# A change to a kernel

A Trainium2 kernel in raw Bass. Each change is traced through the code before it is run; then its result is given, and at the end why.

## The inputs

From the reference program:

~~~python
D_MODEL = 2048
BATCH = 1
SEQ = 256
DEPTH = 2
HEAD_DIM = 128
ATTN_WIDTH = D_MODEL // 2
N_Q_HEADS = ATTN_WIDTH // HEAD_DIM
N_KV_HEADS = max(1, N_Q_HEADS // 4)
GQA_GROUP = N_Q_HEADS // N_KV_HEADS
KV_WIDTH = N_KV_HEADS * HEAD_DIM
WINDOW = 128
BLOCK = 128
GMLP_WIDTH = D_MODEL - ATTN_WIDTH
GMLP_HEAD_DIM = 128
N_GMLP_HEADS = GMLP_WIDTH // GMLP_HEAD_DIM
CHUNK = 128
IN_WIDTH = ATTN_WIDTH + 2 * KV_WIDTH + 2 * GMLP_WIDTH
D_FF = 5632
CONV_WIDTH = 3
ROPE_THETA = 10000.0
EPS = 1e-6
MASK_VALUE = -1e30
DEPTH_2 = 1
CTX_LEN = 256
GRID_W = 64
N_MOD = 6
D_MIX = D_MODEL
HY_W = D_MIX // 2
HY_GROUPS = 8
HY_ORDER = 2
HY_PROJ = (HY_ORDER + 1) * HY_W
HY_CONV = 3
HY_POS_EMB = 33
HY_FILT_H = 64
HY_TARGET = 1e-2
HY_FAST = 0.3
HY_SLOW = 1.5
SSD_W = D_MIX - HY_W
SSD_HEADDIM = 64
SSD_HEADS = SSD_W // SSD_HEADDIM
SSD_GROUPS = 2
SSD_HPG = SSD_HEADS // SSD_GROUPS
SSD_STATE = 128
SSD_CONV = 3
SSD_CHUNK = 128
SSD_XBC = SSD_W + 2 * SSD_GROUPS * SSD_STATE
def setup_inputs(seed=0):
    out = dict(first_inputs(seed))
    for name, value in second_inputs(seed + 1).items():
        if name != "x":
            out[name + "_2"] = value
    return out
def setup_inputs(seed=0):
    import zlib
    import numpy as np
    out = dict(_drawn_inputs(seed))
    spreads = {}
    factors = {'norm1_g': 3.058,
     'q_norm_g': 8.0,
     'k_norm_g': 8.0,
     'sink': 8.0,
     'sgu_ln_g': 8.0,
     'sgu_ln_b': 8.0,
     'b_s': 7.067,
     'attn_out_g': 5.664,
     'sgu_out_g': 5.943,
     'norm2_g': 5.311,
     'conv_b': 8.0,
     'ctx_2': 6.403,
     'c_ctx_2': 8.0,
     'norm1_w_2': 11.172,
     'hy_conv_b_2': 37.171,
     'filt_freq_2': 2.672,
     'hy_norm_w_2': 56.856,
     'ssd_conv_b_2': 64.0,
     'ssd_d_2': 64.0,
     'ssd_norm_w_2': 56.0,
     'norm2_w_2': 11.215}
    for name, (base, spread) in spreads.items():
        noise = np.random.default_rng([zlib.crc32(name.encode()), seed]).standard_normal(out[name].shape)
        drawn = base * np.exp(spread * noise) if base else spread * noise
        out[name] = jnp.asarray(drawn.astype(out[name].dtype))
    for name, factor in factors.items():
        out[name] = (out[name] * factor).astype(out[name].dtype)
    return out
~~~

## The kernel

This version passes the check below. Parts that the changes do not touch are left out, as marked.

~~~python
import math
import numpy as np
D, TOK, TT, P = 2048, 256, 2, 128
KT = D // P
CH = 512
NS = 4
HD, NQ, NKV = 128, 8, 2
DFF = 5632
FT = DFF // P
NPAIR = DFF // CH
EPS = 1e-6
HYW = SSW = 1024
HY_EMB, HY_HID = 33, 64
NH, PH = 16, 64
# ... lines 15 to 43 left out
def program(nc, t, out):
# ... lines 45 to 49 left out
    ds = bass.ds
    base = [(nc.sbuf_base + 31) // 32 * 32]
    def sb(name, shape, dtype=F32, at=None):
        size = 4 * int(np.prod(shape[1:]))
        if at is None:
            at = base[0]
            base[0] = at + (size + 31) // 32 * 32
        return nc.alloc_sbuf_tensor_at(name, shape, dtype, offset=at), at
# ... lines 58 to 69 stand in the diff
    band, at_band = sb("band_sb", [P, TT, TOK])
    one, zero = sbt("one", [P, 1]), sbt("zero", [P, 1])
    table, at_table = sb("table", [P, 408])
    staged = sbt("staged", [P, 5, P])
    mod = sbt("mod", [P, 96, 2])
    b_ada = sbt("b_ada_sb", [P, 96])
    silu_c = sbt("silu_c", [P, 2, KT])
# ... lines 77 to 97 left out
    ss2, rstd2 = sbt("ss2", [P, 2, 16]), sbt("rstd2", [P, 2, 16])
    in_h, U = sb("in_h", [P, KT, TOK], F32R)
    in_l = sbt("in_l", [P, KT, TOK], F32R)
# ... lines 101 to 148 left out
    at = lambda kb: U + int(kb * 1024)
# ... lines 150 to 164 left out
    hy = [sbt(f"hy{i}", [P, TT, HYW], at=at(64 + 8 * i)) for i in range(3)]
    xs = [sbt(f"xs_{n}", [P, TT, SSW], at=at(88 + 8 * i)) for i, n in enumerate(("x", "ctx"))]
# ... lines 167 to 172 left out
    dt_raw, dt_abs, dt_exp, dt_w, dt_w2, dt_q, dt_relu, dt_v, dt_da, dt_cum, dt_wc = dtn
    xw = [sbt(f"xw{i}", [P, TT, SSW], at=at(72 + 8 * i)) for i in range(2)]
    xdt = [sbt(f"xdt{i}", [P, TT, SSW], at=at(32 + 8 * i)) for i in range(2)]
    off_t = [sbt(f"off_t{i}", [P, CH], at=at(60 + 2 * i)) for i in range(2)]
    dlh = [sbt(f"dlh{i}", [P, 2, 3 * P], at=at(3 * i)) for i in range(2)]
    decays = [sbt(f"decays{i}", [P, 2, 3 * P], at=at(6 + 3 * i)) for i in range(2)]
    cbm = sbt("cbm", [P, 2, 2, 3 * P], at=at(12))
    h_sum = sbt("h_sum", [P, TT, HYW], at=at(0))
    h_0 = sbt("h_0", [P, TT, HYW], at=at(8))
# ... lines 182 to 193 stand in the diff
    hdn = [sbt("hdn0", [HY_HID, TOK], at=at(86)), sbt("hdn1", [HY_HID, TOK], at=at(112))]
    feats = sbt("feats_sb", [HY_EMB, TOK], at=at(112))
    g_rows = [sbt(f"g_rows{i}", [P, D], at=at(96 + 8 * i)) for i in range(2)]
    g_diag = sbt("g_diag", [P, 4, P], at=at_junk2)
    hid_h = sbt("hid_h", [P, KT, TOK], F32R, at(32))
    hid_l = sbt("hid_l", [P, KT, TOK], F32R, at(48))
# ... lines 200 to 203 left out
    masks = sbt("masks_sb", [P, 5, P], at=at_cos)
# ... lines 205 to 207 left out
    ps = lambda n: nc.alloc_psum_tensor(n, [P, CH], F32)
    acc = [[ps(f"acc{p}{i}") for i in range(TT)] for p in range(2)]
    tb = [ps(f"turn{i}") for i in range(2)]
# ... lines 211 to 213 left out
    w_hi = [sem(f"w_hi{s}") for s in range(NS)]
    w_lo = [sem(f"w_lo{s}") for s in range(NS)]
    w_free = [sem(f"w_free{s}") for s in range(NS)]
    acc_free = [sem(f"acc_free{p}") for p in range(2)]
    t_full = [sem(f"t_full{b}") for b in range(2)]
    t_free = [sem(f"t_free{b}") for b in range(2)]
# ... lines 220 to 222 left out
    stat, rstd = sem("stat"), sem("rstd")
# ... lines 224 to 235 left out
    idft_in, fnorm_in, x_up = sem("idft_in"), sem("fnorm_in"), sem("x_up")
    decay_in, fw3_in = sem("decay_in"), sem("fw3_in")
    mt_used, y_done = sem("mt_used"), sem("y_done")
# ... lines 239 to 241 left out
    xw_s, dlh_s, mt_s = sem("xw_s"), sem("dlh_s"), sem("mt_s")
    side_full = [sem(f"side_full{b}") for b in range(2)]
    side_free = [sem(f"side_free{b}") for b in range(2)]
    gate2_s, ssd_sq, mix_s = sem("gate2_s"), sem("ssd_sq"), sem("mix_s")
    sin_arg, sin_s, filt_s, filtered = sem("sin_arg"), sem("sin_s"), sem("filt_s"), sem("filtered")
    yf_s, conv_s, gdiag_s = sem("yf_s"), sem("conv_s"), sem("gdiag_s")
# ... lines 248 to 255 left out
    UL = U_UP + 4 * NPAIR
# ... lines 257 to 267 left out
    def rows(w, r0, n, c0, width=CH):
        return w[ds(r0, n * P), ds(c0, width)].rearrange("(k p) n -> p k n", p=P)
# ... lines 270 to 274 left out
    def layer_rows(name, l, n):
        return t[name][ds(l, 1)].rearrange("o (r p) -> (o r) p", p=P)
    W_X, W_H, W_Z = 3 * HYW, 0, 3 * HYW + SSW + 512 + 32
    CHUNKS = [(W_X, 24, CH), (W_X + CH, 28, CH), (W_X + 2 * CH, 32, 256), (W_X + 3 * CH, None, 32)]
    CHUNKS += [(W_H + c * CH, 4 * c, 0) for c in range(6)] + [(W_Z + c * CH, None, 0) for c in range(2)]
    DT = 3
# ... lines 281 to 287 stand in the diff
        return [(FIRST[j] + i, q) for i, q in enumerate([0] if j == DT else range(4) if j < SHARED else (0, 1, None, 2, 3))]
    def ring(n, q=0):
        return n % NS, q * 8 + (R2 + n // NS)
    def numbered(names, first):
        return {n: (i % 2, first + i // 2) for i, n in enumerate(names)}
# ... lines 293 to 298 left out
    for n in list(range(3)) + list(HY_CH):
        streams = "xc" if n < 3 else "x"
# ... lines 301 to 307 left out
    UNITS = numbered(order, UL + 2)
# ... lines 309 to 337 left out
    w_in_b, w_out_b = t["w_in_2"][0], t["w_out_2"][0]
    w1_b, w2_b = t["w_mlp1_2"][0], t["w_mlp2_2"][0]
    V_N1, V_N2, V_HY, V_SSD, V_CB, V_CW = 0, 16, 32, 40, 48, 84
# ... lines 341 to 351 left out
    def _(sp):
        def piece(src, s, r, n=4):
# ... lines 354 to 359 left out
        for r0, n, src in ((0, 16, t["c_2"][0]), (16, 16, t["c_ctx_2"])):
# ... lines 361 to 363 left out
        with sp.Fori(0, 2) as l:
# ... lines 365 to 375 left out
            for c, col in enumerate(IN_COLS):
                for s in range(NS):
                    piece(rows(w_in2, l * D + s * CH, 4, col), s, rnd(l, R_IN + c))
                if c == 0:
                    for dst, src in (
                        (gqk[:, 0], t["q_norm_g"][ds(l, 1)]), (gqk[:, 1], t["k_norm_g"][ds(l, 1)]),
                    ):
                        sp.dma_start(dst, src.rearrange("o (h d) -> o h d", h=2).to_broadcast([P, 2, 64])).then_inc(params, 16)
                    for dst, name, n in ((sink, "sink", NQ), (ln_g, "sgu_ln_g", 1024), (ln_b, "sgu_ln_b", 1024)):
                        sp.dma_start(dst[:], t[name][ds(l, 1)].to_broadcast([P, n])).then_inc(params, 16)
                    sp.wait_ge(x_sq, 16)
                    sp.dma_start(ws_raw[:], t["w_s"][ds(l, 1)].rearrange("o h p q -> p (o h) q")).then_inc(params, 16)
# ... lines 388 to 398 left out
        sp.wait_ge(t_full[0], unit(1, U_TAB)[1])
        sp.wait_ge(t_full[1], unit(1, U_TAB + 1)[1])
# ... lines 401 to 407 left out
        sp.dma_start(dt_b[:], t["dt_bias_2"].rearrange("o d h -> o (d h)").to_broadcast([P, 32])).then_inc(params2, 16)
        sp.dma_start(a_log[:], t["a_log_2"].rearrange("o d h -> o (d h)").to_broadcast([P, 32])).then_inc(params2, 16)
        sp.dma_start(d_res[:], t["ssd_d_2"].to_broadcast([P, NH])).then_inc(params2, 16)
# ... lines 411 to 415 left out
        sp.dma_start(masks[:], t["masks"]).then_inc(params2, 16)
        sp.dma_start(fw1[:], t["filt_w1_2"][0]).then_inc(filt_in, 16)
        sp.dma_start(fw2[:], t["filt_w2_2"][0]).then_inc(filt_in, 16)
        def piece2(n, src):
            s, r = ring(n)
            piece(src, s, r)
        for j, (col, _, _) in enumerate(CHUNKS):
            if j == DT:
                s, r = ring(FIRST[j])
                sp.wait_ge(w_free[s], r)
                sp.dma_start(dt_view(raw[s]), w_in_b[:, col:col + 32].rearrange("(k p) n -> p k n", p=P)).then_inc(w_loaded[s], 16)
                for u in ("tab", "tab2"):
                    sp.wait_ge(t_free[UNITS[u][0]], UNITS[u][1] + 1)
                sp.dma_start(dft[:], t["dft"]).then_inc(filt_in, 16)
                sp.dma_start(feats[:], t["feats"]).then_inc(filt_in, 16)
                continue
            for n, s in pieces_of(j):
                if s is None:
                    i, k = ADA2[n]
# ... lines 435 to 452 stand in the diff
            for n in range(32):
                c, k = n // NS % 4, n % NS
                if n < 16:
                    src = rows(w1_b, k * CH, 4, q * D + c * CH)
                else:
                    src = rows(w2_b, q * D + k * CH, 4, c * CH)
# ... lines 459 to 465 left out
    def _(pool):
        def root(k, dst, src, width):
            pool.wait_ge(stat, k)
            nc.gpsimd.tensor_tensor(dst, src, nhalf[:, 0:width], ALU.pow).then_inc(rstd, 1)
        def ctx_sums(i):
            m = pool.snap(i * KT)
            for k in range(KT):
# ... lines 473 to 476 left out
                if k == 0:
                    nc.gpsimd.tensor_tensor(ada_sum[1][:], ada_term[0][:], zero[:].to_broadcast([P, CH]), ALU.add).then_inc(term_used, 1)
# ... lines 479 to 505 left out
    def _(act_):
# ... lines 507 to 509 left out
        def gained_hi(l, u0, kt0, n, col):
            for i in range(n // 2):
                b, k = unit(l, u0 + i)
                act_.wait_ge(t_full[b], k)
                for j in range(2):
                    kt = 2 * i + j
# ... lines 516 to 721 left out
        def split_hi2(n, q=0):
            s, r = ring(n, q)
            act_.wait_ge(w_loaded[s], r * 16)
            if n == FIRST[DT]:
                nc.scalar.activation(dt_view(hi[s]), dt_view(raw[s]), ACT.Copy).then_inc(w_hi[s], 1)
            else:
                nc.scalar.activation(hi[s][:], raw[s][:], ACT.Copy).then_inc(w_hi[s], 1)
# ... lines 729 to 755 left out
        for u, at_, n in (("tab", V_N1, V_CW), ("tab2", V_CW, 108)):
# ... lines 757 to 761 left out
        for j in range(12):
            for n, s in pieces_of(j):
# ... lines 764 to 792 left out
                if (j, s) in ((SHARED + 3, 2), (SHARED + 4, 0)):
                    i = j - SHARED - 3
                    act_.wait_ge(sin_arg, i + 1)
                    nc.scalar.activation(hdn[i][:], hdn_a[:], ACT.Sin).then_inc(sin_s, 1)
            if j == DT:
                continue
            sl, r = ring(pieces_of(j)[-1][0])
            act_.wait_ge(w_free[sl], r + 1)
            for st_ in ("xc" if j < SHARED else "x"):
                p, k = USES["in", j, st_]
                for i in range(TT):
# ... lines 804 to 806 left out
                    else:
                        cols = 256 if (j, st_) == (2, "c") else CH
                        a = nc.scalar.activation(conv_buffers(j, st_)[0][:, i, 0:cols], acc[p][i][:, 0:cols], ACT.Copy)
                a.then_inc(acc_free[p], 1)
        for g in range(2):
            with act_.Fori(0, 4) as hp:
                for m in range(2):
                    h = act_.snap(hp * 2 + (8 * g + m))
                    for d in range(2):
                        b, k = UNITS["E", 0, d]
                        if d == 0:
                            act_.wait_ge(mt_used, h + 1)
                        act_.wait_ge(t_full[b], h + k)
                        nc.scalar.activation(decays[m][:, d], tb[b][:, 0:3 * P], ACT.Exp).then_inc(t_free[b], 1)
        act_.wait_ge(gate2_s, 1)
        for i in range(TT):
# ... lines 823 to 829 stand in the diff
                a = nc.scalar.activation(g_diag[:, f], ident[:], ACT.Copy, scale=mod[:, kt + f, 0:1])
            a.then_inc(gdiag_s, 1)
            b, k = UNITS["g", i]
            act_.wait_ge(t_full[b], k)
            nc.scalar.activation(g_rows[i // 4][:, (i % 4) * CH:(i % 4 + 1) * CH], tb[b][:], ACT.Copy).then_inc(t_free[b], 1)
        for name, kt0, col in (("ssd", 8, V_SSD), ("hy", 0, V_HY)):
            for i in range(4):
                b, k = UNITS[name, i]
                act_.wait_ge(t_full[b], k)
                for f in range(2):
                    kt = 2 * i + f
                    a = nc.scalar.activation(in_h[:, kt0 + kt], tb[b][:, f * TOK:(f + 1) * TOK], ACT.Copy, scale=table2[:, col + kt:col + kt + 1])
                a.then_inc(part2_hi, 1)
        def x_squares2(count, c):
# ... lines 844 to 853 stand in the diff
            xq = None if last else 0
            for n in range(32):
                if not (last and n >= 30):
                    s = (MLP0 + n + 2) % NS
                    r = ring(MLP0 + n + 2, q)[1]
                    act_.wait_ge(w_loaded[s], r * 16)
                    nc.scalar.activation(hi[s][:], raw[s][:], ACT.Copy).then_inc(w_hi[s], 1)
                if n % NS == 1 and 1 <= n // NS <= 4:
                    c = n // NS - 1
                    for u in range(2):
                        act_.wait_ge(t_full[u], kq + (MLP_U + c))
                        nc.scalar.activation(hid_h[:, 4 * c + 2 * u:4 * c + 2 * u + 2].rearrange("p k n -> p (k n)"), tb[u][:], ACT.Copy).then_inc(hid_hi, 1)
                if n < 16 and n % NS == 3:
                    p = n // NS % 2
                    act_.wait_ge(w_free[(MLP0 + n) % NS], ring(MLP0 + n, q)[1] + 1)
# ... lines 869 to 877 left out
    def _(dve):
        def split_lo(s, r, n=4):
            dve.wait_ge(w_hi[s], r)
            nc.vector.tensor_tensor(lo[s][:, 0:n], raw[s][:, 0:n], hi[s][:, 0:n].bitcast(F32), ALU.subtract).then_inc(w_lo[s], 1)
        def gained_lo(l, u0, kt0, n, col, h0):
            for i in range(n // 2):
                b, k = unit(l, u0 + i)
                dve.wait_ge(part_hi, l * 48 + (h0 + 2 * i + 2))
                for j in range(2):
                    kt = 2 * i + j
# ... lines 888 to 891 left out
        def normalise(l, k, sq):
# ... lines 893 to 896 left out
            dve.wait_ge(rstd, l * 7 + k)
            for i in range(TT):
                nc.vector.tensor_scalar(x_diag[:, i], ident[:], x_rstd[:, i:i + 1], None, ALU.mult).then_inc(xn_ready, 1)
        def modulate(i):
            dve.wait_ge(ada_post, i + 1)
            nc.vector.tensor_tensor(mod[:, ds(i * 4, 4)], side[0][:, 0:8].rearrange("p (f c) -> p f c", c=2),
                                    b_ada[:, ds(i * 4, 4)].unsqueeze(2).to_broadcast([P, 4, 2]), ALU.add).then_inc(ada_mod, 1)
# ... lines 904 to 931 left out
        with dve.Fori(0, 2) as l:
# ... lines 933 to 935 left out
            def head_sums(heads, n, at, scale, bias):
                ss = head_ss[:, at:at + TT * n]
                nc.vector.tensor_tensor(squares[:, :, 0:n], qk[:, :, heads:heads + n], qk[:, :, heads:heads + n], ALU.mult)
                dve.drain()
                nc.vector.tensor_reduce(ss.rearrange("p (t h) -> p t h", t=TT), squares[:, :, 0:n], X_AXIS, ALU.add)
                dve.drain()
                return nc.vector.tensor_scalar(ss, ss, scale, bias, ALU.mult, ALU.add)
# ... lines 943 to 1159 left out
        def split_lo2(n):
            s, r = ring(n)
            dve.wait_ge(w_hi[s], r)
            v = dt_view if n == FIRST[DT] else lambda w: w[:]
            nc.vector.tensor_tensor(v(lo[s]), v(raw[s]), v(hi[s]).bitcast(F32), ALU.subtract).then_inc(w_lo[s], 1)
# ... lines 1165 to 1175 left out
        def whole(names, full, low, high, which, shift, done):
# ... lines 1177 to 1180 left out
            for i, u in enumerate(names):
                b, k = UNITS[u]
                dve.wait_ge(t_full[b], k)
                for f in range(2):
                    kt = 2 * i + f
# ... lines 1186 to 1209 left out
        def step_widths():
            sl, r = ring(FIRST[DT])
# ... lines 1212 to 1253 left out
        for m, (kt, c, v) in enumerate(((16, 0, V_N1), (16, 1, V_N1), (64, 0, V_N2))):
# ... lines 1255 to 1283 left out
        for j in range(12):
            for n, s in pieces_of(j):
                if n + 2 in ADA2:
                    i, q = ADA2[n + 2]
                    sl, r = ring(n + 2)
                    dve.wait_ge(w_loaded[sl], r * 16)
                    c_sums(ada_last[i - 22], raw[sl], 4 * q, 4).then_inc(w_hi[sl], 1)
                    dve.drain().then_inc(w_lo[sl], 1)
                    dve.sem_inc(w_free[sl], 1)
# ... lines 1293 to 1308 left out
                if (j, s) == (SHARED + 1, 3):
# ... lines 1310 to 1312 left out
                    for d in range(2):
                        nc.vector.tensor_tensor(by_head(xw[d]), by_head(xs[1]), per_head(dt_wc[:, 0:2, d * NH:(d + 1) * NH]), ALU.mult).then_inc(xw_s, 1)
# ... lines 1315 to 1324 left out
        LE, GT, ONES, LT, GE = range(5)
        for g in range(2):
            dve.wait_ge(side_full[g], SIDE[g]["CB"] + 1)
            for d, blocks in enumerate((((0, 0, LE), (0, 1, None), (1, 1, LE)), ((1, 0, None), (1, 1, GE), (0, 0, GE)))):
                for n, (si, li, m) in enumerate(blocks):
                    o = cbm[:, g, d, n * P:(n + 1) * P]
                    src = side[g][:, si * TOK + li * P:si * TOK + (li + 1) * P]
                    if m is None:
                        a = nc.vector.tensor_copy(o, src)
# ... lines 1334 to 1355 stand in the diff
                for d in range(2):
                    dve.wait_ge(side_full[d], SIDE[d]["off", g, i] + 1)
                    nc.vector.tensor_tensor(off_t[d][:].rearrange("p (h w) -> p h w", w=PH), side[d][:].rearrange("p (h w) -> p h w", w=PH),
                                            dt_cum[:, i, d * NH + 8 * g:d * NH + 8 * g + 8].unsqueeze(2).to_broadcast([P, 8, PH]), ALU.mult).then_inc(side_free[d], 1)
                for d in range(2):
                    dve.drain()
                    nc.vector.tensor_tensor(xs[0][:, i, ch], xs[0][:, i, ch], off_t[d][:], ALU.add)
# ... lines 1363 to 1367 left out
        nc.vector.tensor_tensor(xs[0][:], xs[0][:], zg[:], ALU.mult).then_inc(gate2_s, 1)
        dve.wait_ge(ssd_sq, 1)
        nc.vector.tensor_scalar(ss2[:, 0, 0:4], ss2[:, 0, 0:4], 1.0 / 512, EPS, ALU.mult, ALU.add).then_inc(stat, 1)
        dve.wait_ge(rstd, 17)
        y_groups = xs[0][:].rearrange("p t (g w) -> p (t g) w", w=CH)
        nc.vector.tensor_tensor(y_groups, y_groups, rstd2[:, 0, 0:4].unsqueeze(2).to_broadcast([P, 4, CH]), ALU.mult).then_inc(mix_s, 1)
        dve.wait_ge(decay_in, 16)
        for o in range(2):
# ... lines 1376 to 1395 left out
            nc.vector.scalar_tensor_tensor(h_0[:], h_1[:], -1.0, h_0[:], ALU.mult, ALU.max).then_inc(filtered, 1)
# ... lines 1397 to 1403 left out
            for c in range(2):
                ch = slice(c * CH, (c + 1) * CH)
                dve.wait_ge(filt_s, 6 * o + 4 + c + 1)
                for m in range(2):
# ... lines 1408 to 1414 stand in the diff
                ch = slice(c * CH, (c + 1) * CH)
                dve.wait_ge(filt_s, 12 + 2 * o + c + 1)
                for m, (zi, zj) in enumerate(((0, 1), (1, 0))):
                    for ft in range(TT):
                        nc.vector.tensor_tensor(Yf[c][m][:, ft], acc[zi][ft][:], K[o][0][:, ft, ch], ALU.mult)
                        a = nc.vector.tensor_tensor(Yt[ft][:], acc[zj][ft][:], K[o][1][:, ft, ch], ALU.mult)
# ... lines 1421 to 1429 left out
            for c in range(2):
# ... lines 1431 to 1438 left out
                nc.vector.tensor_tensor(hy[0][:, :, ch], hy_t[:], hy[1 + o][:, :, ch], ALU.mult).then_inc(conv_s, 1)
                dve.drain()
        nc.vector.tensor_tensor(hy_sq[:], hy[0][:], hy[0][:], ALU.mult)
        dve.drain()
# ... lines 1443 to 1452 stand in the diff
                for f in range(2):
                    kt = 2 * i + f
# ... lines 1455 to 1460 stand in the diff
                a = nc.vector.tensor_tensor(res_t[p][:, i], acc[p][i][:], g_rows[g][:, ch], ALU.mult)
# ... lines 1462 to 1473 stand in the diff
        def hidden(q, last):
            hq = 8 * q if last else dve.snap(q * 8)
            aq = 4 * q if last else dve.snap(q * 4)
            for n in range(32):
                if not (last and n >= 30):
                    s = (MLP0 + n + 2) % NS
                    r = ring(MLP0 + n + 2, q)[1]
                    dve.wait_ge(w_hi[s], r)
                    nc.vector.tensor_tensor(lo[s][:], raw[s][:], hi[s][:].bitcast(F32), ALU.subtract).then_inc(w_lo[s], 1)
# ... lines 1483 to 1489 left out
                if n % NS == 3:
                    c, p = n // NS % 4, n // NS % 2
                    if n >= 16:
                        dve.wait_ge(w_free[(MLP0 + n) % NS], ring(MLP0 + n, q)[1] + 1)
# ... lines 1494 to 1507 left out
    def _(pe):
        def product(p, s, r, ah_, al_, k0, n, ktn):
            pe.wait_ge(w_lo[s], r)
            for k in range(n):
                kt = k0 + k
                for i in range(TT):
                    tok = slice(i * P, (i + 1) * P)
# ... lines 1515 to 1517 left out
            last.then_inc(w_free[s], 1)
        def ada_total(i):
            pe.wait_ge(ada_mod, i + 1)
            pe.wait_ge(a_used, i * ADA_PIECES + (ADA_PIECES + 2))
            pe.wait_ge(term_used, i * KT + (KT + 2))
# ... lines 1523 to 1535 left out
        def turn_normed1(l, u0):
            for u in range(KT // 2):
                b, k = unit(l, u0 + u)
                pe.wait_ge(t_free[b], k)
                for i in range(4):
                    kt, j = 2 * u + i // 2, i % 2
# ... lines 1542 to 1548 left out
        with pe.Fori(0, 2) as l:
# ... lines 1550 to 1655 left out
            def turn_chunk(j, c):
                pe.wait_ge(acc_free[c], l * AL[c] + j * 2 + (reads[c] + 2))
                for u in range(2):
# ... lines 1659 to 1663 left out
                    last.then_inc(t_full[u], 1)
# ... lines 1665 to 1687 left out
                    ada_total(l * NPAIR + (NPAIR - 1))
            reads[0] += 2 * NPAIR
            reads[1] += 2 * NPAIR
            with pe.Fori(1, 4) as c:
                r = pe.snap(rnd(l, R_DN) + c * 3)
# ... lines 1693 to 1699 stand in the diff
            wh, wl = (dt_view(hi[s]), dt_view(lo[s])) if dt else (hi[s], lo[s])
            for p, h_, l_, cols in streams:
                for k in range(KT if dt else 4):
                    kt = k0 + k
# ... lines 1704 to 1712 stand in the diff
            pe.wait_ge(acc_free[p], k)
            return p
        def read(use):
            p, k = USES[use]
            pe.wait_ge(acc_free[p], k + 1)
        def fill(u):
            b, k = UNITS[u]
            pe.wait_ge(t_free[b], k)
            return b
        def emptied(u):
            b, k = UNITS[u]
            pe.wait_ge(t_free[b], k + 1)
# ... lines 1725 to 1729 left out
        def turn2(u, blocks, to=None):
# ... lines 1731 to 1736 left out
            last.then_inc(t_full[b], 1)
# ... lines 1738 to 1755 left out
        LE, GT, ONES, LT, GE = range(5)
        def running_sums():
            o = fill_side(0, "cum")
            pe.wait_ge(da_s, 1)
            for m in range(2):
                near = ((LE, GE), (GT, LT))[m]
                for i in range(TT):
                    for d in range(2):
                        at_ = 64 * m + 32 * i + NH * d
                        other = (i == 1) == ((m == 0) == (d == 0))
                        col = lambda k: dt_da[:, 2 * m + k, d * NH:(d + 1) * NH]
# ... lines 1767 to 1777 left out
        def last_total(i):
            sl, r = ring(max(n for n in ADA2 if ADA2[n][0] == i))
            o = fill_side(0, ("ada", i))
            pe.wait_ge(w_free[sl], r + 1)
# ... lines 1782 to 1794 left out
        for j in range(12):
            cols = CHUNKS[j][2]
            streams = [(take(("in", j, "x")), in_h, in_l, 32 if j == DT else CH)]
            if j < SHARED:
                streams.append((take(("in", j, "c")), hc_h, hc_l, cols))
            for n, s in pieces_of(j):
# ... lines 1801 to 1817 left out
                if j == SHARED + 3 and s % 2 == 1:
                    b = fill(f"f{s // 2 + 1}")
                    if s == 1:
                        pe.wait_ge(filt_in, 16 * 8)
                        last = nc.tensor.matmul(tb[b][0:HY_HID, 0:TOK], fw1[:], feats[:], start=True, stop=True)
                    else:
                        pe.wait_ge(sin_s, 1)
                        last = nc.tensor.matmul(tb[b][0:HY_HID, 0:TOK], fw2[:], hdn[0][:], start=True, stop=True)
                    last.then_inc(t_full[b], 1)
        last_total(23)
        pe.wait_ge(bc_s, 1)
        for g in range(2):
            o = fill_side(g, "CB")
# ... lines 1831 to 1864 stand in the diff
                for d in range(2):
# ... lines 1866 to 1877 stand in the diff
                ps_ = fill_side(c, ("norm", o))
                for tt in range(TT):
                    last = nc.tensor.matmul(ps_[:], masks[:, ONES], h_0[:, tt, c * CH:(c + 1) * CH], start=(tt == 0), stop=(tt == 1))
                last.then_inc(side_full[c], 1)
            for c in range(2):
                for m, src in enumerate((h_sum, h_1)):
                    p = take(("K", o, c, m))
                    for ft in range(TT):
                        for tt in range(TT):
                            last = nc.tensor.matmul(acc[m][ft][:], dft[:, m, tt, ft * P:(ft + 1) * P], src[:, tt, c * CH:(c + 1) * CH], start=(tt == 0), stop=(tt == 1))
                last.then_inc(filt_s, 1)
        def spread_gate(i):
# ... lines 1890 to 1893 left out
            last.then_inc(t_full[b], 1)
        pe.wait_ge(idft_in, 32)
        for o in range(2):
            for c in range(2):
                if o > 0:
                    pe.wait_ge(conv_s, c + 1)
# ... lines 1900 to 1907 left out
            for c in range(2):
                pe.wait_ge(yf_s, 2 * o + c + 1)
                for i in range(TT):
                    o_ = fill_side(i, ("conv", o, c))
                    for m in range(2):
# ... lines 1913 to 1928 stand in the diff
        def hidden(q, last_q):
            aq = 4 * q if last_q else pe.snap(q * 4)
            def turn_hidden(c):
                p = c % 2
                pe.wait_ge(hid_sq, aq + (c + 1))
                for u in range(2):
                    pe.wait_ge(t_free[u], aq + (MLP_U + c))
                    for f in range(2 * u, 2 * u + 2):
                        for i in range(TT):
                            at_ = (f % 2) * TOK + i * P
                            last = nc.tensor.transpose(tb[u][:, at_:at_ + P], y2[p][:, i, f * P:(f + 1) * P], ident[:])
                    last.then_inc(t_full[u], 1)
# ... lines 1941 to 1975 left out
~~~

## The check

Each version is built for the chip and then run in the instruction-level simulator with its race detector on. The run must end, and the outputs must be finite and agree with the reference within bounds. A version can fail by a data race, a semaphore race, a deadlock, NaN or inf, wrong values, a read of memory that it has not written, or a refusal by the build. The simulator fills memory that was never written with NaN and refuses most reads of bytes that still belong to an earlier tile. The race detector takes semaphore waits and drains, with what follows from them, as order. Queue order serves between TensorE's matmuls and transposes, except in the row-tile case below; on another engine it does not order a compute instruction's write after an earlier compute instruction's read, whatever the distance. It also counts as data races, when nothing orders them, two engines on one PSUM bank and 32-partition quadrant, reads included; two matmuls from different row tiles of one tiling mode into one bank and quadrant; and two Pool instructions in which different Q7 cores both read or both write the same 16 partitions, the cores being counted from each operand's start partition. A wait on an engine's compute instruction covers its earlier compute instructions. Most reads of SBUF or PSUM bytes last written under another tensor's name are refused, padding included.

## Change 1, to the kernel above

~~~diff
--- before.py
+++ after.py
@@ -58,12 +58,15 @@
     def sbt(name, shape, dtype=F32, at=None):
         return sb(name, shape, dtype, at)[0]
     x_sb = sbt("x_sb", [P, TT, D])
-    raw, lo, hi = [], [], []
+    raw, lo, hi, at_raw, at_hi = [], [], [], [], []
     for s in range(NS):
         r, at = sb(f"w_raw{s}", [P, 4, CH])
         raw.append(r)
+        at_raw.append(at)
         lo.append(sbt(f"w_lo{s}", [P, 4, CH], F32R, at))
-        hi.append(sbt(f"w_hi{s}", [P, 4, CH], F32R))
+        r, at = sb(f"w_hi{s}", [P, 4, CH], F32R)
+        hi.append(r)
+        at_hi.append(at)
     ident = sbt("ident_sb", [P, P])
     cos, at_cos = sb("cos_sb", [P, TT, 64])
     sin = sbt("sin_sb", [P, TT, 2, 64])
@@ -182,12 +185,9 @@
     h_1 = sbt("h_1", [P, TT, HYW], at=at(16))
     r_norm = sbt("r_norm", [P, HYW], at=at(8))
     decay = sbt("decay_sb", [P, TT, HYW], at=at(24))
-    fw3 = sbt("fw3", [HY_HID, 4 * HYW], at=at(96))
     K = [[sbt(f"K{o}{i}", [P, TT, HYW], at=at(32 + 16 * o + 8 * i)) for i in range(2)] for o in range(2)]
     Yf = [[sbt(f"Yf{c}{i}", [P, TT, CH], at=at(8 * c + 4 * i)) for i in range(2)] for c in range(2)]
     Yt = [sbt(f"Yt{i}", [P, CH], at=at(28 + 2 * i)) for i in range(2)]
-    hy_b = sbt("hy_b", [P, 2, HYW], at=at(16))
-    idft = sbt("idft_sb", [P, 2, TT, TOK], at=at(24))
     hy_t = sbt("hy_t", [P, TT, CH], at=at(28))
     hy_sq = sbt("hy_sq", [P, TT, HYW], at=at(0))
     hdn_a, hdn_n = sbt("hdn_a", [HY_HID, TOK], at=at(84)), sbt("hdn_n", [HY_HID, TOK], at=at(85))
@@ -281,7 +281,14 @@
     SHARED = 4
     FIRST = [0, 4, 8, 12] + [13 + 5 * c for c in range(8)]
     OUT0 = FIRST[-1] + 5
+    OUT = [(0, 2), (0, 3), (1, 2), (1, 3), (0, 0), (0, 1), (1, 0), (1, 1)] + [(c, k) for c in (2, 3) for k in range(4)]
+    OUT_FIRST = [min(n for n in range(16) if OUT[n][0] == c) for c in range(4)]
+    OUT_LAST = [max(n for n in range(16) if OUT[n][0] == c) for c in range(4)]
     MLP0 = OUT0 + 16
+    s_hyb, s_fw = (OUT0 + 2) % NS, (OUT0 + 3) % NS
+    hy_b = sbt("hy_b", [P, 2, HYW], at=at_raw[s_hyb])
+    fw3 = [sbt(f"fw3_{o}", [HY_HID, 2 * HYW], at=(at_raw, at_hi)[o][s_fw]) for o in range(2)]
+    idft = sbt("idft_sb", [P, 2, TT, TOK], at=at_hi[s_hyb])
     R2 = rnd(2, 0)
     ADA2 = {FIRST[j] + 2: (22 + (j - SHARED) // 4, (j - SHARED) % 4) for j in range(SHARED, 12)}
     def pieces_of(j):
@@ -435,18 +442,22 @@
                     piece2(n, rows(w_ada2, k * CH, 4, i * CH))
                 else:
                     piece2(n, rows(w_in_b, s * CH, 4, col))
-        for s in range(NS):
-            piece2(OUT0 + s, rows(w_out_b, s * CH, 4, 0))
-        sp.wait_ge(w_free[ring(OUT0 - 1)[0]], ring(OUT0 - 1)[1] + 1)
+        def out_piece(n):
+            c, k = OUT[n]
+            piece2(OUT0 + n, rows(w_out_b, k * CH, 4, c * CH))
+        for n in range(2):
+            out_piece(n)
+        sp.wait_ge(w_free[ring(OUT0 + 2)[0]], ring(OUT0 + 2)[1])
+        sp.dma_start(hy_b[:], t["hy_bias_2"].rearrange("o a n -> o (a n)").to_broadcast([P, 2 * HYW]).rearrange("p (a n) -> p a n", a=2)).then_inc(idft_in, 16)
+        sp.wait_ge(w_free[ring(OUT0 + 3)[0]], ring(OUT0 + 3)[1])
         sp.dma_start(decay[:], t["decay"]).then_inc(decay_in, 16)
-        sp.wait_ge(gate2_s, 1)
-        sp.dma_start(fw3[:], t["filt_w3_2"][0]).then_inc(fw3_in, 16)
-        sp.wait_ge(filtered, 3)
+        for o in range(2):
+            sp.dma_start(fw3[o][:], t["filt_w3_2"][0][:, o * 2 * HYW:(o + 1) * 2 * HYW]).then_inc(fw3_in, 16)
         sp.dma_start(idft[:], t["idft"]).then_inc(idft_in, 16)
-        sp.dma_start(hy_b[:], t["hy_bias_2"].rearrange("o a n -> o (a n)").to_broadcast([P, 2 * HYW]).rearrange("p (a n) -> p a n", a=2)).then_inc(idft_in, 16)
-        for n in range(4, 16):
-            piece2(OUT0 + n, rows(w_out_b, (n % NS) * CH, 4, n // NS * CH))
-            if n == 4:
+        sp.wait_ge(conv_s, 4)
+        for n in range(2, 16):
+            out_piece(n)
+            if n == 8:
                 sp.dma_start(f_norm[:], t["final_norm_w_2"].rearrange("(o n) -> o n", o=1).to_broadcast([P, D])).then_inc(fnorm_in, 16)
         with sp.Fori(0, 4) as q:
             r = sp.snap(q * 8 + R2)
@@ -823,7 +834,6 @@
             for g in range(2):
                 square_sum2(xs[0][:, i, g * CH:(g + 1) * CH], ss2[:, 0, 2 * i + g:2 * i + g + 1])
         act_.drain().then_inc(ssd_sq, 1)
-        act_.wait_ge(filtered, 3)
         for i in range(8):
             kt = (32, 80)[i // 4] + 4 * (i % 4)
             for f in range(4):
@@ -844,10 +854,10 @@
             act_.wait_ge(x_up, count)
             for i in range(TT):
                 square_sum2(x_sb[:, i, c * CH:(c + 1) * CH], x_parts[:, i, c:c + 1]).then_inc(x_sq, 1)
-        for c in range(4):
-            for s in range(NS):
-                split_hi2(OUT0 + NS * c + s + 2)
-            x_squares2(c + 1, c)
+        for n in range(16):
+            split_hi2(OUT0 + n + 2)
+            if n in OUT_LAST:
+                x_squares2(OUT_LAST.index(n) + 1, OUT_LAST.index(n))
         whole_hi([("n2", i) for i in range(8)], in_f, in_h)
         def hidden(q, last):
             kq = q * 4 if last else act_.snap(q * 4)
@@ -1334,22 +1344,29 @@
                     else:
                         a = nc.vector.tensor_tensor(o, src, masks[:, m], ALU.mult)
             a.then_inc(side_free[g], 1)
+        def head_steps(h, m):
+            step = lambda i, d: dt_da[:, i, ds(h + d * NH, 1)]
+            nc.vector.tensor_scalar(dlh[m][:, 0, 0:P], masks[:, GT], step(0, 0), None, ALU.mult)
+            nc.vector.tensor_scalar(dlh[m][:, 0, P:], masks[:, GT:ONES + 1].rearrange("p m q -> p (m q)"), step(1, 0), None, ALU.mult)
+            nc.vector.tensor_scalar(dlh[m][:, 1, 0:P], masks[:, LT], step(1, 1), None, ALU.mult)
+            nc.vector.tensor_scalar(dlh[m][:, 1, P:], masks[:, ONES:LT + 1].rearrange("p m q -> p (m q)"), step(0, 1), None, ALU.mult).then_inc(dlh_s, 1)
+        def head_products(h, g, m):
+            for d in range(2):
+                b, k = UNITS["E", 0, d]
+                dve.wait_ge(t_free[b], h + (k + 1))
+            nc.vector.tensor_tensor(decays[m][:], decays[m][:], cbm[:, g], ALU.mult).then_inc(mt_s, 1)
+        head_steps(0, 0)
         for g in range(2):
-            with dve.Fori(0, 4) as hp:
-                for m in range(2):
-                    h = dve.snap(hp * 2 + (8 * g + m))
-                    step = lambda i, d: dt_da[:, i, ds(h + d * NH, 1)]
-                    nc.vector.tensor_scalar(dlh[m][:, 0, 0:P], masks[:, GT], step(0, 0), None, ALU.mult)
-                    nc.vector.tensor_scalar(dlh[m][:, 0, P:], masks[:, GT:ONES + 1].rearrange("p m q -> p (m q)"), step(1, 0), None, ALU.mult)
-                    nc.vector.tensor_scalar(dlh[m][:, 1, 0:P], masks[:, LT], step(1, 1), None, ALU.mult)
-                    nc.vector.tensor_scalar(dlh[m][:, 1, P:], masks[:, ONES:LT + 1].rearrange("p m q -> p (m q)"), step(0, 1), None, ALU.mult).then_inc(dlh_s, 1)
-                for m in range(2):
-                    h = dve.snap(hp * 2 + (8 * g + m))
-                    dve.drain()
-                    for d in range(2):
-                        b, k = UNITS["E", 0, d]
-                        dve.wait_ge(t_free[b], h + (k + 1))
-                    nc.vector.tensor_tensor(decays[m][:], decays[m][:], cbm[:, g], ALU.mult).then_inc(mt_s, 1)
+            dve.drain()
+            with dve.Fori(0, 4 - g) as hp:
+                head_steps(dve.snap(hp * 2 + (8 * g + 1)), 1)
+                head_products(dve.snap(hp * 2 + 8 * g), g, 0)
+                head_steps(dve.snap(hp * 2 + (8 * g + 2)), 0)
+                head_products(dve.snap(hp * 2 + (8 * g + 1)), g, 1)
+            if g == 1:
+                head_steps(NH - 1, 1)
+                head_products(NH - 2, g, 0)
+                head_products(NH - 1, g, 1)
         for g in range(2):
             for i in range(TT):
                 ch = slice(g * CH, (g + 1) * CH)
@@ -1408,7 +1425,7 @@
                     for ft in range(TT):
                         a = nc.vector.tensor_tensor(K[o][m][:, ft, ch], acc[m][ft][:], r_norm[:, ch], ALU.mult)
                     a.then_inc(acc_free[m], 1)
-        dve.drain().then_inc(filtered, 1)
+        dve.drain()
         dve.wait_ge(idft_in, 32)
         for o in range(2):
             for c in range(2):
@@ -1443,10 +1460,8 @@
         nc.vector.tensor_reduce(ss2[:, 1], hy_sq[:].rearrange("p t (g w) -> p (t g) w", w=P), X_AXIS, ALU.add)
         dve.drain()
         nc.vector.tensor_scalar(ss2[:, 1], ss2[:, 1], 1.0 / P, EPS, ALU.mult, ALU.add).then_inc(stat, 1)
-        dve.wait_ge(rstd, 18)
-        z_groups = hy[0][:].rearrange("p t (g w) -> p (t g) w", w=P)
-        nc.vector.tensor_tensor(z_groups, z_groups, rstd2[:, 1].unsqueeze(2).to_broadcast([P, 16, P]), ALU.mult).then_inc(mix_s, 1)
-        for m, (name, kt0, col) in enumerate((("ssd", 8, V_SSD), ("hy", 0, V_HY))):
+        def mix_low(m):
+            name, kt0, col = (("ssd", 8, V_SSD), ("hy", 0, V_HY))[m]
             for i in range(4):
                 b, _ = UNITS[name, i]
                 dve.wait_ge(part2_hi, 16 + 4 * m + i + 1)
@@ -1455,6 +1470,12 @@
                     a = nc.vector.scalar_tensor_tensor(in_l[:, kt0 + kt], tb[b][:, f * TOK:(f + 1) * TOK], table2[:, col + kt:col + kt + 1],
                                                        in_h[:, kt0 + kt].bitcast(F32), ALU.mult, ALU.subtract)
                 a.then_inc(t_free[b], 1)
+        mix_low(0)
+        dve.wait_ge(rstd, 18)
+        z_groups = hy[0][:].rearrange("p t (g w) -> p (t g) w", w=P)
+        nc.vector.tensor_tensor(z_groups, z_groups, rstd2[:, 1].unsqueeze(2).to_broadcast([P, 16, P]), ALU.mult).then_inc(mix_s, 1)
+        split_lo2(OUT0 + 2)
+        mix_low(1)
         def gated_add(g, p, c):
             ch = slice(c * CH, (c + 1) * CH)
             for i in range(TT):
@@ -1462,12 +1483,14 @@
             a.then_inc(acc_free[p], 1)
             dve.drain()
             nc.vector.tensor_tensor(x_sb[:, :, ch], x_sb[:, :, ch], res_t[p][:], ALU.add).then_inc(x_up, 1)
-        for c in range(4):
-            for s in range(NS):
-                split_lo2(OUT0 + NS * c + s + 2)
-            sl, r = ring(OUT0 + NS * c + 3)
-            dve.wait_ge(w_free[sl], r + 1)
-            gated_add(0, c % 2, c)
+        for n in range(16):
+            if n > 0:
+                split_lo2(OUT0 + n + 2)
+            if n in OUT_LAST:
+                sl, r = ring(OUT0 + n)
+                dve.wait_ge(w_free[sl], r + 1)
+                c = OUT_LAST.index(n)
+                gated_add(0, c % 2, c)
         x_norm(56, 19)
         diagonal(0, x_rstd)
         whole([("n2", i) for i in range(8)], in_f, in_l, in_h, 2, lambda kt: mod[:, 48 + kt, 0:1], 24)
@@ -1693,7 +1716,7 @@
                 pe.wait_ge(acc_free[1], l * AL[1] + c * 2 + (reads[1] - 2))
                 for i in range(12):
                     product(1, i % NS, r + i // NS, ah, al, DN_AT[i], DN_SIZES[i], FT)
-        def product2(n, k0, streams, q=0, ktn=KT):
+        def product2(n, k0, streams, q=0, first=0, final=KT - 1):
             s, r = ring(n, q)
             pe.wait_ge(w_lo[s], r)
             dt = n == FIRST[DT]
@@ -1704,9 +1727,9 @@
                     for i in range(TT):
                         tok = slice(i * P, (i + 1) * P)
                         o = acc[p][i][:, 0:cols]
-                        nc.tensor.matmul(o, h_[:, kt, tok], wh[:, k, 0:cols], start=(kt == 0), stop=False)
+                        nc.tensor.matmul(o, h_[:, kt, tok], wh[:, k, 0:cols], start=(kt == first), stop=False)
                         nc.tensor.matmul(o, h_[:, kt, tok], wl[:, k, 0:cols], start=False, stop=False)
-                        last = nc.tensor.matmul(o, l_[:, kt, tok], wh[:, k, 0:cols], start=False, stop=(kt == ktn - 1))
+                        last = nc.tensor.matmul(o, l_[:, kt, tok], wh[:, k, 0:cols], start=False, stop=(kt == final))
             last.then_inc(w_free[s], 1)
         def take(use):
             p, k = USES[use]
@@ -1831,34 +1854,40 @@
             for i in range(TT):
                 last = nc.tensor.matmul(o[:, i * TOK:(i + 1) * TOK], bcT[:, g, i * P:(i + 1) * P], bcT[:, 2 + g], start=True, stop=True)
             last.then_inc(side_full[g], 1)
+        def head_sums(h, m):
+            pe.wait_ge(dlh_s, h + 1)
+            for d in range(2):
+                b, k = UNITS["E", 0, d]
+                pe.wait_ge(t_free[b], h + k)
+                near, w = (LE, GE)[d], dlh[m]
+                own = ((0, 0), (2 * P, P)) if d == 0 else ((P, 0), (2 * P, 2 * P))
+                across = P if d == 0 else 0
+                for at_, l0 in own:
+                    nc.tensor.matmul(tb[b][:, at_:at_ + P], w[:, d, l0:l0 + P], masks[:, near], start=True, stop=True)
+                part = 2 * P if d == 0 else P
+                nc.tensor.matmul(tb[b][:, across:across + P], w[:, d, 0:P], masks[:, ONES], start=True, stop=False)
+                last = nc.tensor.matmul(tb[b][:, across:across + P], w[:, d, part:part + P], masks[:, near], start=False, stop=True)
+                last.then_inc(t_full[b], 1)
+        def head_outputs(h, g, m, at_):
+            pe.wait_ge(mt_s, h + 1)
+            blk = lambda d, n: decays[m][:, d, n * P:(n + 1) * P]
+            val = lambda d, i: xdt[d][:, i, ds(at_ + g * CH, PH)]
+            for i, terms in enumerate((((0, 0, 0), (1, 0, 1), (1, 2, 0)), ((0, 1, 0), (0, 2, 1), (1, 1, 1)))):
+                for n, (d, blk_n, src) in enumerate(terms):
+                    last = nc.tensor.matmul(acc[g][i][:, ds(at_, PH)], blk(d, blk_n), val(d, src), start=(n == 0), stop=(n == 2))
+            last.then_inc(mt_used, 1)
+        head_sums(0, 0)
         for g in range(2):
             take(("y", g))
-            with pe.Fori(0, 4) as hp:
-                for m in range(2):
-                    h = pe.snap(hp * 2 + (8 * g + m))
-                    pe.wait_ge(dlh_s, h + 1)
-                    for d in range(2):
-                        b, k = UNITS["E", 0, d]
-                        pe.wait_ge(t_free[b], h + k)
-                        near, w = (LE, GE)[d], dlh[m]
-                        own = ((0, 0), (2 * P, P)) if d == 0 else ((P, 0), (2 * P, 2 * P))
-                        across = P if d == 0 else 0
-                        for at_, l0 in own:
-                            nc.tensor.matmul(tb[b][:, at_:at_ + P], w[:, d, l0:l0 + P], masks[:, near], start=True, stop=True)
-                        part = 2 * P if d == 0 else P
-                        nc.tensor.matmul(tb[b][:, across:across + P], w[:, d, 0:P], masks[:, ONES], start=True, stop=False)
-                        last = nc.tensor.matmul(tb[b][:, across:across + P], w[:, d, part:part + P], masks[:, near], start=False, stop=True)
-                        last.then_inc(t_full[b], 1)
-                for m in range(2):
-                    h = pe.snap(hp * 2 + (8 * g + m))
-                    pe.wait_ge(mt_s, h + 1)
-                    at_ = hp * (2 * PH) + m * PH
-                    blk = lambda d, n: decays[m][:, d, n * P:(n + 1) * P]
-                    val = lambda d, i: xdt[d][:, i, ds(at_ + g * CH, PH)]
-                    for i, terms in enumerate((((0, 0, 0), (1, 0, 1), (1, 2, 0)), ((0, 1, 0), (0, 2, 1), (1, 1, 1)))):
-                        for n, (d, blk_n, src) in enumerate(terms):
-                            last = nc.tensor.matmul(acc[g][i][:, ds(at_, PH)], blk(d, blk_n), val(d, src), start=(n == 0), stop=(n == 2))
-                    last.then_inc(mt_used, 1)
+            with pe.Fori(0, 4 - g) as hp:
+                head_sums(pe.snap(hp * 2 + (8 * g + 1)), 1)
+                head_outputs(pe.snap(hp * 2 + 8 * g), g, 0, pe.snap(hp * (2 * PH)))
+                head_sums(pe.snap(hp * 2 + (8 * g + 2)), 0)
+                head_outputs(pe.snap(hp * 2 + (8 * g + 1)), g, 1, pe.snap(hp * (2 * PH) + PH))
+            if g == 1:
+                head_sums(NH - 1, 1)
+                head_outputs(NH - 2, g, 0, 6 * PH)
+                head_outputs(NH - 1, g, 1, 7 * PH)
             nc.tensor.sem_inc(y_done, 1)
         for g in range(2):
             for i in range(TT):
@@ -1866,12 +1895,12 @@
                     o = fill_side(d, ("off", g, i))
                     nc.tensor.matmul(o[:], bcT[:, 2 + g, i * P:(i + 1) * P], states[:, d, g * CH:(g + 1) * CH], start=True, stop=True).then_inc(side_full[d], 1)
         pe.wait_ge(sin_s, 2)
-        pe.wait_ge(fw3_in, 16)
+        pe.wait_ge(fw3_in, 32)
         for o in range(2):
             for i in range(4):
                 p = take(("h", o, i))
                 for tt in range(TT):
-                    last = nc.tensor.matmul(acc[p][tt][:], hdn[1][:, tt * P:(tt + 1) * P], fw3[:, o * 2 * HYW + i * CH:o * 2 * HYW + (i + 1) * CH], start=True, stop=True)
+                    last = nc.tensor.matmul(acc[p][tt][:], hdn[1][:, tt * P:(tt + 1) * P], fw3[o][:, i * CH:(i + 1) * CH], start=True, stop=True)
                 last.then_inc(filt_s, 1)
             pe.wait_ge(filtered, o + 1)
             for c in range(2):
@@ -1913,16 +1942,23 @@
                         for ft in range(TT):
                             last = nc.tensor.matmul(o_[:], idft[:, m, ft, i * P:(i + 1) * P], Yf[c][m][:, ft], start=(m + ft == 0), stop=(m + ft == 2))
                     last.then_inc(side_full[i], 1)
-        for m, (name, src) in enumerate((("ssd", xs[0]), ("hy", hy[0]))):
+        def turn_branch(m):
+            name, src = (("ssd", xs[0]), ("hy", hy[0]))[m]
             pe.wait_ge(mix_s, m + 1)
             for i in range(4):
                 turn2((name, i), [src[:, j, kt * P:(kt + 1) * P] for kt in (2 * i, 2 * i + 1) for j in range(TT)])
-        for i in (2, 3):
-            emptied(("hy", i))
-        for c in range(4):
-            p = take(("out", c))
-            for s in range(NS):
-                product2(OUT0 + NS * c + s, 4 * s, [(p, in_h, in_l, CH)])
+        turn_branch(0)
+        for n, (c, k) in enumerate(OUT):
+            if k == 2 and n < NS:
+                for i in (2, 3):
+                    emptied(("ssd", i))
+            if n == NS:
+                turn_branch(1)
+                for i in (2, 3):
+                    emptied(("hy", i))
+            if n in OUT_FIRST:
+                p = take(("out", c))
+            product2(OUT0 + n, 4 * k, [(c % 2, in_h, in_l, CH)], 0, 4 * OUT[OUT_FIRST[c]][1], 4 * OUT[OUT_LAST[c]][1] + 3)
         pe.wait_ge(diag_s, 3)
         turn_normed("n2", x_sb, 0)
         pe.wait_ge(part2_lo, 24)
~~~

### Trace

1. The hunks, in order.
   - Setup: the addresses of `raw` and `hi` are kept in `at_raw` and `at_hi`.
   - Old `fw3` (at 96), `hy_b` (at 16) and `idft` (at 24) leave the U area. They move into weight slots `s_hyb` and `s_fw`; `fw3` is split into two tensors.
   - `OUT`, `OUT_FIRST`, `OUT_LAST` give a new order of the 16 output-projection pieces.
   - SP queue: two out pieces, then `hy_b`, `decay`, `fw3`, `idft`, a wait `conv_s >= 4`, then pieces 2 to 15.
   - ACT: `wait_ge(filtered, 3)` goes; the split loop follows n, with squares at `OUT_LAST`.
   - DVE: the head loop is skewed by one head; the third `filtered` increment goes; `mix_low` is split in two around `mix_s`; one early `split_lo2(OUT0 + 2)`; the out loop follows n.
   - PE: `product2` takes `first`/`final`; heads are skewed; `fw3_in` is awaited to 32; `turn_branch(1)` moves to n == NS.

2. Slots and sizes. `FIRST[11] = 13 + 35 = 48`, so OUT0 = 53. `s_hyb = 55 % 4 = 3`, `s_fw = 56 % 4 = 0`. A slot is 4·512·4 = 8192 bytes. `hy_b` is 2·1024·4 = 8192, each `fw3` part 2048·4 = 8192, `idft` 2·2·256·4 = 4096. All fit.

3. Do the new tenants overwrite live weights? `ring(55)` is slot 3, round R2+13; the previous user is piece 51 (round R2+12), whose PE product brings `w_free[3]` to R2+13, the value SP awaits. `ring(56)` is slot 0, round R2+14, and piece 52 supplies it. PE's product had waited `w_lo`, which had waited `w_hi`, so ACT and DVE are finished too. Closed by the two `sp.wait_ge(w_free...)` lines.

4. Do later pieces overwrite the tenants early? `sp.wait_ge(conv_s, 4)` precedes piece 55. The fourth `conv_s` is a DVE instruction after every convolution on that engine, and those consumed PE results computed from `idft` and, before that, `fw3`. ACT's write of `hi[3]` follows `w_loaded`. No race here.

5. Does dropping `filtered >= 3` expose `g_rows` (U+96 to 112)? The old `fw3` load into those same bytes waited only for `gate2_s`. ACT still waits `gate2_s >= 1` before its squares and the gate rows, and `fw3` is no longer there. Other users of `at_junk2` are in lines left out. The visible ACT writes before it end in `act_.drain()`.

6. Head loop. First trip, g = 0: PE issues sums(0), then sums(1), outputs(0), sums(2), outputs(1). DVE issues steps(0), then steps(1), products(0), steps(2), products(1). Could steps(2) overwrite `dlh[0]` while PE reads it for head 0? products(0) waits `t_free >= 0 + k + 1`, which ACT sends after PE's `t_full`; the read is over. Trip hp = 3 of g = 0: sums(7), outputs(6), sums(8), outputs(7). For g = 1 three trips: the last is sums(13), outputs(12), sums(14), outputs(13); then the tail gives 15, 14, 15. Heads 0 to 15 are each covered once on both engines. `cbm` writes are followed by the `dve.drain()` at the head of each g. This closes.

7. Accumulation flags. For c = 0 the pieces are n = 0, 1, 4, 5 with k = 2, 3, 0, 1. `first = 4·2 = 8`, `final = 4·1 + 3 = 7`. The first matmul has kt 8, the last kt 7; correct. For c = 1, n = 2, 3, 6, 7, the same. Both groups are open at once but in `acc[0]` and `acc[1]`, separate PSUM tensors. By the Trainium skill's PSUM page a start flag clears bits over a bank, so separate banks do no harm. Rows k·512 match `in_h` kt 4k, with ssd at kt0 = 8. Consistent.

8. Now the order of PE, DVE and ACT around the output projection. Question: can PE reach `turn_branch(1)`? PE does `turn_branch(0)`, waits for ssd units 2 and 3 to be emptied, then runs n = 0 and n = 1 on pieces 53 and 54. Their splits belong to the input loop, which runs two pieces ahead, since the old out loop began at `OUT0 + 2`. Then n = 2: `product2(OUT0 + 2, ...)` executes `pe.wait_ge(w_lo[s], r)` for slot 3, round R2+13. `turn_branch(1)` stands under `if n == NS`, hence after the products n = 2 and n = 3.

9. Who raises `w_lo[3]` to R2+13? DVE, in `split_lo2(OUT0 + 2)`, placed after `mix_s` and before `mix_low(1)`. It first executes `dve.wait_ge(w_hi[s], r)`. The DVE side up to there can move: `mix_low(0)` needs ssd units, which PE has turned.

10. Who raises `w_hi[3]` to R2+13? ACT, in `split_hi2(OUT0 + 2)`, the n = 0 trip of `for n in range(16)`. That loop comes after the printed loop `for name, kt0, col in (("ssd", 8, V_SSD), ("hy", 0, V_HY))`, which the diff leaves untouched. In its second half ACT executes `act_.wait_ge(t_full[b], k)` for `UNITS["hy", 0]`. Only `turn2(("hy", 0), ...)` inside `turn_branch(1)` sends that.

11. So the cycle is: PE at n = 2 waits `w_lo[3]`; DVE waits `w_hi[3]`; ACT waits `t_full` of ("hy", 0); PE sends that only at n = 4. Could an older count satisfy a wait? Piece 51 leaves `w_hi[3]` and `w_lo[3]` at R2+12, one short of R2+13. Loading is not the block: `conv_s` reaches 4 before `mix_s` 2, so piece 55 arrives in `raw[3]`. Queues run in order, so no engine can step around its wait. Nor could piece 56 escape: its `split_lo2(OUT0 + 3)` follows `mix_low(1)`, which waits `part2_hi >= 21`, again from ACT's hy half.

12. The cycle is certain on every schedule and follows from printed lines. The earlier places examined (slots, heads, gate rows) showed no fault ahead of it. The forecast is that PE, DVE and ACT stop waiting on each other in the output projection, and the run never ends.

Verdict before the run: it deadlocks (chance of passing: 3 in 100).

### Result

The version deadlocked.

~~~text
DeadlockException: Deadlock detected!
simulate(): machine quiescent with 66 timeline(s) still parked — deadlock:
  core 0 I-10783: parked on SemWait { wait: SyncWait { sync_type: semaphore, id: 111, ant_name: Some("w_lo3"), wait_mode: sem_ge_imm, wait_value: Some(104), wait_reg: None }, receive_overhead_ns: 29 }
  core 0 I-10800:
~~~

## Trying a fix

Step 11 found it: the `w_lo3` wait for 104 is PE's `w_lo[3]` wait at n = 2; the message is cut after I-10800. A repair must split pieces `OUT0 + 2` and `OUT0 + 3` on ACT and DVE before their hy halves, keeping PE's four early ssd products.

~~~diff
--- before.py
+++ after.py
@@ -844,4 +844,7 @@
             nc.scalar.activation(g_rows[i // 4][:, (i % 4) * CH:(i % 4 + 1) * CH], tb[b][:], ACT.Copy).then_inc(t_free[b], 1)
         for name, kt0, col in (("ssd", 8, V_SSD), ("hy", 0, V_HY)):
+            if name == "hy":
+                for n in (2, 3):
+                    split_hi2(OUT0 + n)
             for i in range(4):
                 b, k = UNITS[name, i]
@@ -856,5 +859,6 @@
                 square_sum2(x_sb[:, i, c * CH:(c + 1) * CH], x_parts[:, i, c:c + 1]).then_inc(x_sq, 1)
         for n in range(16):
-            split_hi2(OUT0 + n + 2)
+            if n > 1:
+                split_hi2(OUT0 + n + 2)
             if n in OUT_LAST:
                 x_squares2(OUT_LAST.index(n) + 1, OUT_LAST.index(n))
@@ -1476,4 +1480,5 @@
         nc.vector.tensor_tensor(z_groups, z_groups, rstd2[:, 1].unsqueeze(2).to_broadcast([P, 16, P]), ALU.mult).then_inc(mix_s, 1)
         split_lo2(OUT0 + 2)
+        split_lo2(OUT0 + 3)
         mix_low(1)
         def gated_add(g, p, c):
@@ -1485,5 +1490,5 @@
             nc.vector.tensor_tensor(x_sb[:, :, ch], x_sb[:, :, ch], res_t[p][:], ALU.add).then_inc(x_up, 1)
         for n in range(16):
-            if n > 0:
+            if n > 1:
                 split_lo2(OUT0 + n + 2)
             if n in OUT_LAST:
~~~

ACT now needs only the loads of the two pieces, which follow `conv_s >= 4`, and DVE needs only ACT; neither waits for `turn_branch(1)`. PE can then finish n = 2 and n = 3 and turn the hy half. Each piece is still split once, so the counts hold. The remaining risk is a fault in the later output loop or in bytes named by left-out lines, which the deadlock would have hidden; the printed waits there close. Chance of passing: 85 in 100.

The patched version passed the check.

The run confirms that the output projection completes and that nothing behind the deadlock fails the check; the patched version was not run on a chip. The patch cures the fault and keeps the four early ssd products. It gives up a little freedom: the hy halves on ACT and DVE now stand behind the loads and splits of both pieces. Matching 104 to n = 2 rests on `R2`, whose value is left out. The four hunks were tested only together.

## Why change 1 failed

The rule that decides the case is that an engine's queue cannot pass its own wait: an instruction needed for another engine's progress must not stand behind a wait that this progress feeds. The code and the message show it. Before the change PE turned both branches ahead of the first output product, so these splits could safely come last. A chip would hang too: the Trainium skill's hang page names unsatisfiable semaphore waits as a cause (not run on a chip).

The trace in hindsight. The forecast was right, by the true cause. Steps 8 to 11 decided it, and their recounts hold: OUT0 = 53, slot 3, round R2+13, `part2_hi` 21.

Step 5 is false in "waited only for `gate2_s`": SP's queue had first waited `w_free` of piece 52 to `ring(OUT0 - 1)[1] + 1`. Its conclusion is unaffected.

Step 8 rests on left-out lines for the splits of pieces 53 and 54. The patched version keeps the new tenants, the skewed heads and the dropped `filtered` wait and passes the check, so those doubts close for the simulator.

To carry over. When a producer's work on one engine is moved behind a consumer's first steps, list for each engine what stands ahead of the instructions those steps need. Here the high splits of pieces 55 and 56 and the low split of piece 56 stood behind the units whose turning was postponed; the low split of piece 55 stood ahead of them but waited for its high split.
